# A change to a kernel

A Trainium2 kernel in raw Bass. Each change is traced through the code before it is run; then its result is given, and at the end why.

## The inputs

From the reference program:

~~~python
D_MODEL = 1024
BATCH = 1
SEQ = 256
DEPTH = 1
DEC_BATCH = 8
DEC_SEQ = 8
PAST_LEN = 2048
PAGE_SIZE = 128
HEAD_DIM = 64
MIX_WIDTH = D_MODEL
CONV_CH = MIX_WIDTH // 4
CONV_K = 31
NSA_HEADS = MIX_WIDTH // 2 // HEAD_DIM
NSA_KV_HEADS = max(1, NSA_HEADS // 4)
GQA_GROUP = NSA_HEADS // NSA_KV_HEADS
CMP_BLOCK = 64
SEL_BLOCK = 64
N_SEL = 16
WINDOW = 512
Q_BLOCK = 64
FORCE_SCORE = 1e4
RET_HEADS = MIX_WIDTH // 4 // HEAD_DIM
RET_CHUNK = 128
N_EXPERTS = 32
TOP_K = 4
D_FF = D_MODEL
SWIGLU_LIMIT = 7.0
SWIGLU_ALPHA = 1.702
MOE_BLOCK = 128
PLE_DIM = 256
DEEPNORM_ALPHA = (2 * DEPTH) ** 0.25
DEEPNORM_BETA = (8 * DEPTH) ** -0.25
LN_EPS = 1e-5
NEG_INF = -1e30
TINY = 1e-30
COL_CONV = 2 * CONV_CH
COL_Q = NSA_HEADS * HEAD_DIM
COL_KV = 6 * NSA_KV_HEADS * HEAD_DIM
COL_GATE = 3 * NSA_HEADS
COL_RET = 4 * RET_HEADS * HEAD_DIM
IN_COLS = COL_CONV + COL_Q + COL_KV + COL_GATE + COL_RET
kernel_name = 'hybrid_conv_nsa_retention_moe_decoder_step'
~~~

The reference program's inputs, by name, type and shape:

~~~text
x_prompt: float32 [1, 256, 1024]
x_sample: float32 [8, 8, 1024]
p_prompt: float32 [1, 1, 256, 256]
p_sample: float32 [1, 8, 8, 256]
cache_nsa_kv: float32 [1, 160, 128, 4, 2, 64]
cache_win_kv: float32 [1, 8, 512, 2, 2, 64]
state_ret: float32 [1, 8, 4, 64, 64]
state_conv: float32 [1, 8, 30, 256]
page_table: int32 [8, 16]
w_in: float32 [1, 1024, 2840]
w_out: float32 [1, 1024, 1024]
conv_w: float32 [1, 31, 256]
conv_b: float32 [1, 256]
conv_ln_g: float32 [1, 256]
conv_ln_b: float32 [1, 256]
ret_norm_g: float32 [1, 256]
ln1_g: float32 [1, 1024]
ln1_b: float32 [1, 1024]
w_router: float32 [1, 1024, 32]
b_router: float32 [1, 32]
w_up: float32 [1, 32, 1024, 2048]
b_up: float32 [1, 32, 2048]
w_down: float32 [1, 32, 1024, 1024]
b_down: float32 [1, 32, 1024]
w_ple: float32 [1, 256, 1024]
w_plg: float32 [1, 1024, 1024]
ln2_g: float32 [1, 1024]
ln2_b: float32 [1, 1024]
~~~

## The kernel

This version passes the check below. Parts that the changes do not touch are left out, as marked.

~~~python
import math
F = 4
D, NPR, NB, TS = 1024, 256, 8, 8
NSM = NB * TS
NT = NPR + NSM
KT = D // 128
HD, HEADS, KV, GQ = 64, 8, 2, 4
PAST, PAGE = 2048, 128
NPG = PAST // PAGE
WIN = 512
RH, CC, CK = 4, 256, 31
NE, TOPK, FF, PLE = 32, 4, 1024, 256
CAP = 128
ROUNDS = -(-NT // CAP)
# ... lines 15 to 17 left out
MT = [128, 128, 64]
TQ, TCK, TSK, TWK, TRQ, TRK, TA, TG, TCV, TSV, TWV, TGATE, TRV, TRG = 0, 4, 5, 6, 7, 9, 11, 13, 15, 16, 17, 18, 19, 21
NTILE = 23
def const_layout():
# ... lines 22 to 25 left out
    out, ends = {}, []
    for group in (sizes, late):
        at = 0
# ... lines 29 to 33 left out
def constants():
    import numpy as np
    lay, n, n_late, late = const_layout()
    early, retention = np.zeros((128, n), np.float32), np.zeros((128, n_late), np.float32)
# ... lines 38 to 48 left out
    b2, g, i, t = r // 64, r // 32 % 2, r // 8 % 4, r % 8
# ... lines 50 to 55 left out
    ds = q[None, :] - q[:, None]
# ... lines 57 to 74 left out
    for k in range(4):
        ok = (q[None, :] // 8 == (2 * k + b2)[:, None]) & ((q % 8)[None, :] <= t[:, None])
# ... lines 77 to 79 left out
    put("pick", np.stack([(q[:, None] == ((2 * k + b2) * 8 + t)[None, :]) * 1.0 for k in range(4)], 1))
# ... lines 81 to 89 left out
    return early, retention
def jobs():
# ... lines 92 to 118 left out
    out += [(w, m, c) for m in range(3) for c in range(2) for w in ("plg", "ple")]
    out += [("rank", m) for m in range(3)] + [("count",), ("GT",)]
    out += [("bd", m, c) for m in range(3) for c in range(2)]
    return {n: k for k, n in enumerate(out)}
def build(nc, A, O):
# ... lines 124 to 130 stand in the diff
    LAY, NCONST, NLATE, LATE = const_layout()
    TE, VE, SE, GE = nc.tensor, nc.vector, nc.scalar, nc.gpsimd
    ctx = ExitStack()
    with ctx:
        def sem(name):
# ... lines 136 to 142 stand in the diff
        top_i = ctx.enter_context(nc.sbuf_tensor("top_i", [128, 3, 8], u32))
        conv_w = ctx.enter_context(nc.sbuf_tensor("conv_w", [128, 2, CK + 1], f32))
        psum = ctx.enter_context(nc.psum_tensor("psum", [128, 8, 512], f32))
        def split(a, dims):
            if len(dims) == 1:
                return a
            names = "abcd"[:len(dims)]
# ... lines 150 to 177 stand in the diff
        def const(name, *dims):
            o, n = LAY[name]
            return split((late_sb if name in LATE else early_sb)[:, o:o + n], dims or (n,))
        ident, ones = const("ident"), const("ones")
        rc = Cut(R0, M0)
# ... lines 183 to 185 left out
        xT = Cut(M0, X0).take(KT, NT)
        mixT = Cut(M0, X0).take(KT, NT)
        hT = mixT
        xc = Cut(X0, SIZE)
        w_in = Cut(X0 + 3 * 1024, SIZE).take(4, KT, 128)
        win = xc.take(4, 2, 512)
        PT = xc.take(22, 128)
        assert xc.at <= X0 + 3072 + 4096
        xc.at = X0 + 3072 + 4096
        convP, convS, convY = xc.take(2, CK - 1 + NPR), xc.take(2, NB, CK - 1 + TS), xc.take(2, NT)
        vecs = xc.take(3, CC)
        cm, vcr = xc.take(NB, 2, 32), xc.take(2, 128)
        pc2 = Cut(X0, X0 + 3072 + 4096)
# ... lines 199 to 201 left out
        v_wide = Cut(X0, X0 + 2048).take(RH, NB, 64)
# ... lines 203 to 212 left out
        su = Cut(U0 + 11 * NT, C0)
        S, Qbd, Vnew = su.take(2688), su.take(NB, 64), su.take(128)
        ru = Cut(U0 + 11 * NT, C0)
# ... lines 216 to 218 left out
        conv_t = Cut(C0 - NPR, C0).take(NPR)
        assert ru.at <= C0 - NPR and su.at <= C0 - NPR
        acc = Cut(U0, C0).take(3, D)
        h = Cut(U0 + 3 * D, C0).take(3, D)
        ln = Cut(R0, M0).take(4, D)
        ec = Cut(X0, SIZE)
        wr, br, pT = ec.take(KT, NE), ec.take(NE), ec.take(2, NT)
        bup = ec.take(NE, 16)
        NI = ROUNDS * NE
        rank_all, gate_all = ec.take(3, NI + 8), ec.take(3, NI + 8)
        Mk, G = ec.take(3, NE), ec.take(3, NE)
        lg, etmp, top8, idxf, g4 = ec.take(NE), ec.take(NE), ec.take(8), ec.take(8), ec.take(8)
# ... lines 231 to 243 stand in the diff
        batch_means = sem("batch_means")
        conv_in, vec_in, wout_in, plg_in, ple_in = sem("conv_in"), sem("vec_in"), sem("wout_in"), sem("plg_in"), sem("ple_in")
        sin_in, xrow_in, ln1_in, ln2_in, moe_in = sem("sin_in"), sem("xrow_in"), sem("ln1_in"), sem("ln2_in"), sem("moe_in")
        vnew_in = sem("vnew_in")
        conv_e, conv_ready = sem("conv_e"), sem("conv_ready")
        gsig_ready, qbd_ready = sem("gsig_ready"), sem("qbd_ready")
        means_ready, cmp_max, cmp_exp, pcm_ready = sem("means_ready"), sem("cmp_max"), sem("cmp_exp"), sem("pcm_ready")
        pgc_ready = sem("pgc_ready")
        s_max, s_exp, s_fac, s_scaled = sem("s_max"), sem("s_exp"), sem("s_fac"), sem("s_scaled")
        pmean_ready, pc_max, pc_exp, pc_ready = sem("pmean_ready"), sem("pc_max"), sem("pc_exp"), sem("pc_ready")
        p_max, p_exp, p_fac, p_scaled = sem("p_max"), sem("p_exp"), sem("p_fac"), sem("p_scaled")
        kd_ready, qd_ready, rets_ready = sem("kd_ready"), sem("qd_ready"), sem("rets_ready")
        ret_e, ret_done, convn_in, conv_sig, mix_ready = sem("ret_e"), sem("ret_done"), sem("convn_in"), sem("conv_sig"), sem("mix_ready")
# ... lines 257 to 263 stand in the diff
        y_stored, var_ready, std_ready = sem("y_stored"), sem("var_ready"), sem("std_ready")
        y_ready, scattered, added, y_out = sem("y_ready"), sem("scattered"), sem("added"), sem("y_out")
        rows_out, states_out, wincopy_out, conv_out = sem("rows_out"), sem("states_out"), sem("wincopy_out"), sem("conv_out")
        dve_step, act_step, pool_step, dve_loop, dve_tail = sem("dve_step"), sem("act_step"), sem("pool_step"), sem("dve_loop"), sem("dve_tail")
        def bank(job):
            return JOB[job] % 8
        def ps(job):
            return psum[:, bank(job), :]
        def full(eng, job):
            eng.wait_ge(bank_full[bank(job)], JOB[job] // 8 + 1)
# ... lines 274 to 278 left out
        def steps(eng, s, start=0):
            n = [0]
            def seen(ins):
                n[0] += 1
                ins.then_inc(s, 1)
# ... lines 284 to 289 stand in the diff
        @block.sync
        def _(sp):
            sp.dma_start(page_ids[:, :], A["page_table"]).then_inc(ids_in, 16)
            page_regs = [sp.alloc_register(f"page{n}") for n in range(4)]
            def page_value(reg):
                return sp.snap(reg, min_val=0, max_val=A["pages"].shape[0] - 1)
            def page_loads(b, dst, part, here):
                with sp.Fori(0, NPG // 4) as k:
                    sp.load(page_regs, page_ids[0:1, bass.ds(k * 4 + b * NPG, 4)])
                    pages = [page_value(reg) for reg in page_regs]
                    for n, page in enumerate(pages):
                        sp.dma_start(dst[:, bass.ds(k * 1024 + n * 256, 256)],
                                     A["pages"][bass.ds(page, 1), :, part * 256:part * 256 + 256].rearrange("a p n -> (a p) n")).then_inc(here, 16)
            def cmp_load(b):
                if b >= 2:
                    sp.wait_ge(batch_means, b - 1)
                page_loads(b, cmp_slot[:, b % 2].rearrange("p a b c -> p (a b c)"), 0, cmp_here[b % 2])
            def sel_load(b):
                if b >= 4:
# ... lines 309 to 315 stand in the diff
            for b in (0, 1):
                cmp_load(b)
            for b in (0, 1):
                sel_load(b)
# ... lines 320 to 324 left out
            sp.dma_start(late_sb, A["late"]).then_inc(late_in, 16)
            sp.dma_start(s_in, A["state_ret"]).then_inc(sin_in, 16)
            sp.dma_start(w_ple, A["w_ple"]).then_inc(ple_in, 16)
# ... lines 328 to 330 left out
            sp.dma_start(w_out, A["w_out"]).then_inc(wout_in, 16)
            full(sp, ("o", 3))
            sp.dma_start(w_plg, A["w_plg"]).then_inc(plg_in, 16)
# ... lines 334 to 342 left out
            sp.dma_start(pT, A["pT"]).then_inc(moe_in, 16)
            sp.dma_start(bup, A["b_up"]).then_inc(moe_in, 16)
            sp.dma_start(bdn[0:NE, :], A["b_down"]).then_inc(moe_in, 16)
            up = A["w_up"].rearrange("e (k p) n -> e k p n", p=128)
# ... lines 347 to 382 stand in the diff
                return TE.matmul(out, lhsT, rhs, start=start, stop=stop, skip_group_check=True)
            def turn(out, in_):
                return TE.transpose(out, in_, ident[0:in_.shape[0], 0:in_.shape[0]])
            def close(ins, job):
                ins.then_inc(bank_full[bank(job)], 1)
            def tok(m):
                return slice(m * 128, m * 128 + MT[m])
            pe.wait_ge(x_in, 16)
            for j in range(NTILE):
# ... lines 392 to 394 left out
                for k in range(KT):
                    last = mm(ps(job)[:, 0:NT], w_in[:, j % 4, k], xT[:, k], k == 0, k == KT - 1)
# ... lines 397 to 411 left out
            for p in range(4):
                last = mm(ps(("gates",))[:, 24 * p:24 * p + 24], const("pick", 4, 128)[0:64, p], gsig[0:64, 2], True, True)
# ... lines 414 to 416 left out
            half = [slice(b2 * 64, b2 * 64 + 64) for b2 in range(2)]
            def sample_cmp(p):
                job = ("sc", p)
                open_bank(pe, job)
                for b2 in range(2):
                    last = mm(ps(job)[half[b2], 0:32], Qbd[:, 2 * p + b2], cm[:, 2 * p + b2, 0], True, True)
                close(last, job)
            def sample_values(p):
                job = ("vc", p)
                open_bank(pe, job)
                for b2 in range(2):
                    last = turn(ps(job)[0:32, b2 * 128:b2 * 128 + 128], cm[:, 2 * p + b2, 1])
                close(last, job)
            def sample_importance(p):
# ... lines 431 to 433 left out
                close(mm(ps(job)[:, 0:32], const("headsum"), pcm, True, True), job)
            def sample_scores(p):
                for c in range(6):
                    job = ("sw", p, c)
                    open_bank(pe, job)
                    for b2 in range(2):
                        b = 2 * p + b2
                        pe.wait_ge(sel_here[b % 4], 16 * 17 * (b // 4 + 1))
                        if c == 0:
                            last = mm(ps(job)[half[b2], :], Qbd[:, b], win[:, b % 4, 0], True, True)
                        elif c == 1:
                            mm(ps(job)[half[b2], 0:64], Qbd[:, b], uT[:, TWK, NPR:NT], True, True)
# ... lines 446 to 452 stand in the diff
                out = ps(job)[:, cols]
# ... lines 454 to 460 stand in the diff
            sample_cmp(0)
            sample_importance(0)
            sample_values(0)
            for p in range(4):
# ... lines 465 to 494 left out
            def prompt_scores(qi, hh):
                i, g = hh % 4, hh // 4
                gp = slice(g * 64, g * 64 + 64)
# ... lines 498 to 501 left out
                mm(ps(job)[:, 0:Kq], q, uT[gp, TSK, 0:Kq], True, True)
                close(mm(ps(job)[:, 256:256 + Kq], q, uT[gp, TWK, 0:Kq], True, True), job)
            for qi in range(2):
                for g in range(2):
                    job = ("pc", qi, g)
                    open_bank(pe, job)
                    gp = slice(g * 64, g * 64 + 64)
                    for i in range(4):
                        last = mm(ps(job)[:, 4 * i:4 * i + 4], uT[gp, TQ + i, qi * 128:qi * 128 + 128], cmp_p[gp, 0], True, True)
# ... lines 511 to 616 left out
            for m in range(3):
# ... lines 618 to 620 left out
                for k in range(4):
                    src = (convR if k < 2 else retR)[0:MT[m], m, (k % 2) * 128:(k % 2) * 128 + 128]
# ... lines 623 to 638 left out
            for m in range(3):
                for c in range(2):
                    job = ("hT", m, c)
                    open_bank(pe, job)
                    pe.wait_ge(h_ready, m + 1)
# ... lines 644 to 667 left out
            for m in range(3):
                job = ("rank", m)
                open_bank(pe, job)
                for j in range(m + 1):
                    w = const("lower") if j == m else ones
                    last = mm(ps(job)[0:MT[m], 0:NE], w[0:MT[j], 0:MT[m]], Mk[0:MT[j], j], j == 0, j == m)
# ... lines 674 to 676 left out
            for j in range(3):
                last = mm(ps(job)[:, 0:NE], ones[0:MT[j], :], Mk[0:MT[j], j], j == 0, j == 2)
# ... lines 679 to 681 left out
            for m in range(3):
                last = turn(ps(job)[0:NE, tok(m)], G[0:MT[m], m])
            close(last, job)
            freed(pe, ("GT",))
            for m in range(3):
                for c in range(2):
                    job = ("bd", m, c)
                    open_bank(pe, job)
                    close(mm(ps(job)[0:MT[m], :], GTs[0:NE, tok(m)], bdn[0:NE, c * 512:c * 512 + 512], True, True), job)
            for job in list(JOB)[-8:]:
                freed(pe, job)
            def gather(i1):
                pe.wait_ge(P_ready, i1)
                for k in range(KT):
                    if k == 4:
                        pe.wait_ge(PGT_ready, i1)
                    for m in range(3):
                        last = mm(psum[:, 6 + k // 4, (k % 4) * CAP:(k % 4 + 1) * CAP], h[0:MT[m], m, k * 128:k * 128 + 128],
                                  P[0:MT[m], m], m == 0, m == 2)
                last.then_inc(gathered, 1)
            def scatter(i):
                pe.wait_ge(y_ready, i + 1)
                pe.wait_ge(PGT_ready, i + 1)
                for n in range(6):
# ... lines 706 to 708 left out
                    mm(psum[:, 6 + c, :], PGT[0:CAP, m * 128:m * 128 + 128], y[0:CAP, c * 512:c * 512 + 512], True, True)\
                        .then_inc(scattered, 1)
            gather(1)
            n_ready = items_ready
            pe.wait_ge(n_ready, 1)
            n_items = pe.value_load(items_i[0:1, 0:1], min_val=NE, max_val=NI)
            with pe.Fori(0, ROUNDS) as r:
                with pe.If(n_items > r * NE):
# ... lines 717 to 730 stand in the diff
                        for m in range(3):
                            last = turn(psum[:, 7, tok(m)], PG[0:MT[m], m])
                        last.then_inc(PG_turned, 1)
                        pe.wait_ge(hu_ready, i * 4 + 4)
                        for half_ in range(2):
                            for s in range(2):
                                for j in range(4 * half_, 4 * half_ + 4):
                                    cols = hu[:, 2 * j * 128 + s:2 * (j + 1) * 128:2]
# ... lines 739 to 754 stand in the diff
            seen = steps(act, act_step)
            def root(n, v):
                act.wait_ge(var_ready, n + 1)
                SE.activation(v, v, ACT.Sqrt).then_inc(std_ready, 1)
            def take(job, *pairs):
                full(act, job)
                for dst, src in pairs:
                    last = SE.activation(dst, src, ACT.Copy)
                last.then_inc(bank_free[bank(job)], 1)
# ... lines 764 to 772 left out
            for j in range(NTILE):
                full(act, ("proj", j))
                scale = 0.125 if j in (TQ, TQ + 1, TQ + 2, TQ + 3, TRK, TRK + 1) else 1.0
                SE.activation(uT[:, j], ps(("proj", j))[:, 0:NT], ACT.Copy, scale=scale).then_inc(bank_free[bank(("proj", j))], 1)
# ... lines 777 to 780 left out
            SE.activation(uT[:, TG:TG + 2], uT[:, TG:TG + 2], ACT.Sigmoid).then_inc(conv_e, 1)
            for m in range(3):
# ... lines 783 to 787 left out
                SE.activation(gsig[0:M, m], gateR[0:M, m], ACT.Sigmoid).then_inc(gsig_ready, 1)
# ... lines 789 to 792 left out
            act.dma_start(Vnew[0:64], kvR[0:64, 2, 5]).then_inc(vnew_in, 16)
            act.dma_start(Vnew[64:128], kvR[0:64, 2, 3]).then_inc(vnew_in, 16)
            def exp_s(p, n):
                a, b = ((0, 576), (576, 2688))[n]
                act.wait_ge(s_max, 2 * p + n + 1)
                SE.activation(S[:, a:b], S[:, a:b], ACT.Exp, bias=nmx[:, n + 1:n + 2],
                              accum_out=sums[:, n + 1:n + 2]).then_inc(s_exp, 1)
            def scale_s(p, n):
                a, b = ((0, 576), (576, 2688))[n]
                act.wait_ge(s_fac, 2 * p + n + 1)
                SE.activation(S[:, a:b], S[:, a:b], ACT.Copy, scale=fac[:, n + 1:n + 2]).then_inc(s_scaled, 1)
            for p in range(4):
                exp_s(p, 0)
                act.wait_ge(cmp_max, p + 1)
                SE.activation(st, st, ACT.Exp, bias=nmx[:, 0:1], accum_out=sums[:, 0:1]).then_inc(cmp_exp, 1)
# ... lines 808 to 818 left out
            SE.activation(pcs, pcs, ACT.Exp).then_inc(pc_exp, 1)
            def soften(m):
                Kq = 128 * (m // 8 + 1)
                for b2 in range(2):
                    act.wait_ge(p_max, 2 * m + b2 + 1)
                    SE.activation(Sp[:, m % 4, b2, 0:Kq], Sp[:, m % 4, b2, 0:Kq], ACT.Exp, bias=nmxp[:, m % 4, b2:b2 + 1],
                                  accum_out=sump[:, m % 4, b2:b2 + 1]).then_inc(p_exp, 1)
            def scale_p(m):
                act.wait_ge(p_fac, m + 1)
                Kq = 128 * (m // 8 + 1)
                for b2 in range(2):
                    last = SE.activation(Sp[:, m % 4, b2, 0:Kq], Sp[:, m % 4, b2, 0:Kq], ACT.Copy, scale=facp[:, m % 4, b2:b2 + 1])
# ... lines 831 to 845 left out
            SE.activation(sig[:, 0:2], rgR[:, 0:2], ACT.Sigmoid).then_inc(ret_e, 1)
            SE.activation(sig[0:64, 2], rgR[0:64, 2], ACT.Sigmoid).then_inc(ret_e, 1)
# ... lines 848 to 851 left out
            for m in range(3):
                act.wait_ge(convn_in, m + 1)
                M = MT[m]
                SE.activation(sig[0:M, m], convR[0:M, m], ACT.Sigmoid).then_inc(conv_sig, 1)
            for m in range(3):
                root(6 + m, rstd2[0:MT[m]])
            for m in range(3):
                M = MT[m]
                act.wait_ge(top_ready, m + 1)
                SE.activation(g4[0:M, 0:4], top8[0:M, 0:4], ACT.Exp, bias=r1[0:M, 0:1], accum_out=r1[0:M, 1:2]).then_inc(top_exp, 1)
            for m in range(3):
                M = MT[m]
                for c in range(2):
                    job = ("plg", m, c)
                    full(act, job)
                    if m or c:
                        freed(act, ("ple", m, 0) if c else ("ple", m - 1, 1))
# ... lines 869 to 875 stand in the diff
            with act.Fori(0, ROUNDS) as r:
# ... lines 877 to 893 stand in the diff
        @block.vector
        def _(dve):
            seen = steps(dve, dve_step)
            def take(job, *pairs):
                full(dve, job)
                for dst, src in pairs:
                    last = VE.tensor_copy(dst, src)
                last.then_inc(bank_free[bank(job)], 1)
                freed(dve, job)
# ... lines 903 to 908 left out
            def normed(seen, src, dst, n, width, mvt, stt, rs):
                for k in range(n):
                    w = width // n
                    seen(VE.bn_stats(stt[:, k], src[:, k * w:(k + 1) * w]))
                seen(VE.bn_aggr(mvt, stt[:, 0:n]))
                inverse_root(seen, rs, mvt[:, 1:2])
                seen(VE.tensor_scalar(dst, src, mvt[:, 0:1], rs, SUB, MUL))
# ... lines 916 to 918 left out
            def cache_means(b):
                dve.wait_ge(cmp_here[b % 2], 16 * NPG * (b // 2 + 1))
                for kind in range(2):
                    last = VE.tensor_reduce(cm[:, b, kind].rearrange("p (a b) -> p a b", b=2),
                                            cmp_slot[:, b % 2, :, kind].rearrange("p a (b s) -> p a b s", b=2), AX, ADD)
# ... lines 924 to 933 left out
            VE.tensor_tensor(convP[:, :, CK - 1:], uT[:, TA:TA + 2, 0:NPR], uT[:, TG:TG + 2, 0:NPR], MUL)
            for k in range(2):
                last = VE.tensor_tensor(convS[:, k, :, CK - 1:], uT[:, TA + k, NPR:NT].rearrange("p (b t) -> p b t", t=TS),
                                        uT[:, TG + k, NPR:NT].rearrange("p (b t) -> p b t", t=TS), MUL)
# ... lines 938 to 964 left out
            def add_bias(p):
                if p:
                    full(dve, ("pt", p - 1, 5))
                for c in range(6):
# ... lines 969 to 974 left out
                    else:
                        at = 640 + 512 * (c - 2)
# ... lines 977 to 1022 left out
            for p in range(4):
# ... lines 1024 to 1034 left out
                src = ps(("o", p))[:, 0:128].rearrange("p (b g i t) -> p b g i t", b=2, g=2, i=4)
# ... lines 1036 to 1076 left out
            VE.tensor_tensor(pcs, pcs, mc8.unsqueeze(2).to_broadcast([128, 16, 4]), SUB).then_inc(pc_max, 1)
# ... lines 1078 to 1199 left out
            dve.wait_ge(states_out, 32)
            for m in range(3):
# ... lines 1202 to 1210 left out
                VE.tensor_tensor(h[0:M, m], h[0:M, m], ln[0:M, 1], ADD).then_inc(h_ready, 1)
            dve.wait_ge(h_ready, 3)
# ... lines 1213 to 1219 left out
            for m in range(3):
                M, job = MT[m], ("router", m)
                full(dve, job)
                VE.tensor_tensor(lg[0:M], ps(job)[0:M, 0:NE], br[0:M], ADD).then_inc(bank_free[bank(job)], 1)
# ... lines 1224 to 1227 left out
                VE.tensor_scalar(r1[0:M, 0:1], top8[0:M, 0:1], -1.0, None, MUL).then_inc(top_ready, 1)
# ... lines 1229 to 1242 left out
            for m in range(3):
                M = MT[m]
                for c in range(2):
                    cols = slice(c * 512, c * 512 + 512)
                    freed(dve, ("plg", m, c))
                    s = sg[0:M, 0:512]
                    job = ("ple", m, c)
# ... lines 1250 to 1256 left out
            for m in range(3):
                M, job = MT[m], ("rank", m)
                full(dve, job)
                VE.scalar_tensor_tensor(out=lg[0:M], in0=ps(job)[0:M, 0:NE], scalar=1e4, in1=Mk[0:M, m], op0=ADD, op1=MUL)\
                    .then_inc(bank_free[bank(job)], 1)
                freed(dve, job)
                for r in range(ROUNDS):
                    VE.tensor_scalar(rank_all[0:M, m, r * NE:(r + 1) * NE], lg[0:M], -1e4 - CAP * r, None, ADD)
                    last = VE.tensor_copy(gate_all[0:M, m, r * NE:(r + 1) * NE], G[0:M, m])
# ... lines 1266 to 1268 left out
            VE.tensor_reduce(r1[:, 3:4], ps(job)[:, 0:NE], AX, MAXOP).then_inc(bank_free[bank(job)], 1)
            freed(dve, job)
            seen(VE.tensor_scalar(lg[:, 0:ROUNDS], const("iota")[:, 0:ROUNDS], float(CAP), r1[:, 3:4], MUL, ALU.is_lt))
            seen(VE.tensor_reduce(r1[:, 4:5], lg[:, 0:ROUNDS], AX, ADD))
            seen(VE.tensor_scalar(r1[:, 4:5], r1[:, 4:5], float(NE), None, MUL))
            VE.tensor_copy(items_i[0:1, 0:1], r1[0:1, 4:5]).then_inc(items_ready, 1)
            take(("GT",), (GTs[0:NE], ps(("GT",))[0:NE, 0:NT]))
# ... lines 1276 to 1283 left out
            def choose(seen, out, i, gated):
                for m in range(3):
                    M = MT[m]
                    if gated:
                        last = VE.tensor_scalar(out[0:M, m, 0:CAP], const("iota")[0:M], rank_all[0:M, m, bass.ds(i, 1)],
                                                gate_all[0:M, m, bass.ds(i, 1)], ALU.is_equal, MUL)
                    else:
                        last = VE.tensor_scalar(out[0:M, m], const("iota")[0:M], rank_all[0:M, m, bass.ds(i, 1)],
                                                None, ALU.is_equal)
                return last
# ... lines 1294 to 1299 stand in the diff
            def add_item(i, n):
                m, c = n // 2, n % 2
                dve.wait_ge(scattered, i * 6 + (n + 1))
                a = acc[0:MT[m], m, c * 512:c * 512 + 512]
                VE.tensor_tensor(a, a, psum[0:MT[m], 6 + c, :], ADD).then_inc(added, 1)
            with dve.Fori(0, ROUNDS) as r:
                with dve.If(n_items > r * NE):
                    with dve.Fori(0, NE) as e:
                        i = r * NE + e
                        lseen = steps(dve, dve_loop, i * LINKS)
# ... lines 1310 to 1317 stand in the diff
                            g_t, u_t = (psum[:, 2 * half_ + s, :].rearrange("p (j n) -> p j n", j=4) for s in range(2))
                            gate, up_, sg_ = gg[:, js], uu[:, js], act_sb[:, js]
                            dve.wait_ge(hu_turned, i * 2 + (half_ + 1))
                            lseen(VE.tensor_tensor(gate, g_t, bias[:, 0, js].unsqueeze(2).to_broadcast([128, 4, CAP]), ADD))
                            VE.tensor_scalar(gate, gate, LIMIT, None, ALU.min).then_inc(g_ready, 1)
                            lseen(VE.tensor_tensor(up_, u_t, bias[:, 1, js].unsqueeze(2).to_broadcast([128, 4, CAP]), ADD))
                            lseen(VE.tensor_scalar(up_, up_, LIMIT, -LIMIT, ALU.min, MAXOP))
# ... lines 1325 to 1330 stand in the diff
                add_item(n_items, n)
            tail = steps(dve, dve_tail)
            dve.wait_ge(added, n_items * 6 + 6)
            for m in range(3):
                M = MT[m]
                a = acc[0:M, m]
                normed(tail, a, a, 2, D, mv2[0:M], stats2[0:M], rstd2[0:M])
# ... lines 1338 to 1340 left out
        def _(pool):
# ... lines 1342 to 1346 left out
            for k in range(2):
                parts = [(convY[:, k, 0:NPR], conv_t, lambda t, k=k: convP[:, k, t:t + NPR]),
                         (convY[:, k, NPR:NT].rearrange("p (b t) -> p b t", t=TS),
                          conv_t[:, 0:NSM].rearrange("p (b t) -> p b t", t=TS), lambda t, k=k: convS[:, k, :, t:t + TS])]
                for dst, tmp, src in parts:
                    seen(GE.tensor_scalar(dst, src(0), conv_w[:, k, 0:1], conv_w[:, k, CK:CK + 1], MUL, ADD))
                    for t in range(1, CK):
                        seen(GE.tensor_scalar(tmp, src(t), conv_w[:, k, t:t + 1], None, MUL))
                        seen(GE.tensor_tensor(dst, dst, tmp, ADD))
            pool.dma_start(O["conv_p"], convP[:, :, NPR:NPR + CK - 1]).then_inc(conv_out, 16)
# ... lines 1357 to 1365 left out
            for b in range(NB):
                rows = kvR[b * TS:(b + 1) * TS, 2, 4:6].rearrange("p a b -> p (a b)")
                pool.dma_start(O["win_s"][b, WIN - TS:WIN], rows).then_inc(rows_out, 16)
            freed(pool, ("rS", 1))
            pool.dma_start(O["ret_p"], S2).then_inc(states_out, 16)
# ... lines 1371 to 1376 stand in the diff
            pool.wait_ge(conv_out, 48)
            pool.wait_ge(wincopy_out, 16)
            pool.wait_ge(rows_out, 16 * 13)
            pool.wait_ge(states_out, 32)
            pool.wait_ge(y_stored, 48)
    return nc
def lay_out(x):
# ... lines 1384 to 1386 left out
    rows = np.concatenate([a["x_prompt"].reshape(NPR, D), a["x_sample"].reshape(NSM, D)])
    pr = np.concatenate([a["p_prompt"].reshape(NPR, PLE), a["p_sample"].reshape(NSM, PLE)])
    w = a["w_in"][0]
    at = {}
    o = 0
    for name, n in (("a", 256), ("g", 256), ("q", 512), ("kv", 768), ("gate", 24), ("rq", 256), ("rk", 256), ("rv", 256), ("rg", 256)):
        at[name] = w[:, o:o + n]
        o += n
    q = at["q"].reshape(D, KV, GQ, HD)
    kv = at["kv"].reshape(D, 6, 128)
    cols = [q[:, :, i].reshape(D, 128) for i in range(4)] + [kv[:, 0], kv[:, 2], kv[:, 4]]
    cols += [at["rq"], at["rk"], at["a"], at["g"], kv[:, 1], kv[:, 3], kv[:, 5], at["gate"], np.zeros((D, 104), w.dtype), at["rv"], at["rg"]]
    cols = np.concatenate(cols, 1)
    assert cols.shape == (D, NTILE * 128)
    w_in = cols.reshape(KT, 128, NTILE, 128).transpose(2, 1, 0, 3)
# ... lines 1402 to 1407 left out
    wo = a["w_out"][0]
    att = wo[256:768].reshape(KV, GQ, HD, D).transpose(1, 0, 2, 3).reshape(512, D)
# ... lines 1410 to 1414 left out
    early, late = constants()
    cw = np.concatenate([a["conv_w"][0], a["conv_b"][0][None]])
    out = dict(
        xT=ktiles(c(rows.T)), pT=ktiles(c(pr.T)), x_rows=rows, w_in=w_in, pages=pages.reshape(len(cache), 128, 512),
        windows=windows, cache_win=wk.reshape(NB, WIN, 256), page_table=a["page_table"].reshape(1, -1),
        w_out=ktiles(wo), w_plg=ktiles(a["w_plg"][0]), w_ple=ktiles(a["w_ple"][0]), w_router=ktiles(a["w_router"][0]),
        b_router=spread(a["b_router"][0]), b_down=a["b_down"][0], w_up=a["w_up"][0], w_down=a["w_down"][0],
        b_up=a["b_up"][0].reshape(NE, 8, 128, 2).transpose(2, 0, 3, 1).reshape(128, NE, 16),
# ... lines 1423 to 1427 left out
        early=early, late=late)
# ... lines 1429 to 1431 left out
def kernel(**inputs):
# ... lines 1433 to 1438 left out
    A = {k: nc.dram_tensor(f"in_{k}", v.shape, mybir.dt.from_np(v.dtype), kind="ExternalInput").ap() for k, v in arrays.items()}
# ... lines 1440 to 1451 left out
~~~

## The check

Each version is built for the chip and then run in the instruction-level simulator with its race detector on. The run must end, and the outputs must be finite and agree with the reference within bounds. A version can fail by a data race, a semaphore race, a deadlock, NaN or inf, wrong values, a read of memory that it has not written, or a refusal by the build. The simulator fills memory that was never written with NaN and refuses most reads of bytes that still belong to an earlier tile.

## Change 1, to the kernel above

~~~diff
--- before.py
+++ after.py
@@ -124,7 +124,7 @@
     from contextlib import ExitStack
     import concourse.bass as bass
     from concourse import mybir
-    f32, i32, u32 = mybir.dt.float32, mybir.dt.int32, mybir.dt.uint32
+    f32, f32r, i32, u32 = mybir.dt.float32, mybir.dt.float32r, mybir.dt.int32, mybir.dt.uint32
     ALU, ACT, AX = mybir.AluOpType, mybir.ActivationFunctionType, mybir.AxisListType.X
     MUL, ADD, SUB, MAXOP = ALU.mult, ALU.add, ALU.subtract, ALU.max
     JOB = jobs()
@@ -136,7 +136,13 @@
             return ctx.enter_context(nc.semaphore(name))
         def many(name, n):
             return [sem(f"{name}{k}") for k in range(n)]
-        SIZE = 52960
+        SLOT = 2048
+        SIZE = 52960 - 8 * SLOT
+        with nc.sbuf_tensor("early", [128, 8 * SLOT], f32) as early_part:
+            pass
+        w_hi = ctx.enter_context(nc.sbuf_tensor("w_hi", [128, 3, SLOT], f32r))
+        w_lo = ctx.enter_context(nc.sbuf_tensor("w_lo", [128, 3, SLOT], f32r))
+        x_split = ctx.enter_context(nc.sbuf_tensor("x_split", [128, 4, 8 * CAP], f32r))
         arena = ctx.enter_context(nc.sbuf_tensor("arena", [128, SIZE], f32))
         page_ids = ctx.enter_context(nc.sbuf_tensor("page_ids", [1, NB * NPG], i32))
         items_i = ctx.enter_context(nc.sbuf_tensor("items_i", [1, 1], i32))
@@ -150,28 +156,28 @@
             return a.rearrange(f"p ({' '.join(names)}) -> p {' '.join(names)}",
                                **{x: d for x, d in zip(names, dims)})
         class Cut:
-            def __init__(self, at, end):
-                self.at, self.end = at, end
+            def __init__(self, at, end, of=None):
+                self.at, self.end, self.of = at, end, arena if of is None else of
             def take(self, *dims):
-                a = arena[:, self.at:self.at + math.prod(dims)]
+                a = self.of[:, self.at:self.at + math.prod(dims)]
                 self.at += math.prod(dims)
                 assert self.at <= self.end, (dims, self.at, self.end)
                 return split(a, dims)
-        SLOT = 2048
-        U0 = 12 * SLOT
+        U0 = 4 * SLOT
         C0 = U0 + NTILE * NT
         R0 = C0 + NCONST
         M0 = R0 + 3 * (768 + 24 + 768)
         X0 = M0 + KT * NT
-        wslot = Cut(0, U0).take(12, SLOT)
-        sel_slot = Cut(0, 8 * SLOT).take(4, NPG, 2, 128)
-        cmp_slot = Cut(8 * SLOT, U0).take(2, NPG, 2, 128)
-        w_out = Cut(0, 4 * SLOT).take(KT, D)
-        w_plg = Cut(4 * SLOT, 8 * SLOT).take(KT, D)
-        w_ple = Cut(8 * SLOT, 9 * SLOT).take(2, D)
-        late_sb = arena[:, 9 * SLOT:9 * SLOT + NLATE]
+        ec0 = Cut(0, 8 * SLOT, early_part)
+        slots01, slots23 = Cut(0, U0).take(2, NPG, 2, 128), ec0.take(2, NPG, 2, 128)
+        sel_slot = [slots01[:, 0], slots01[:, 1], slots23[:, 0], slots23[:, 1]]
+        cmp_slot = ec0.take(2, NPG, 2, 128)
+        w_out = Cut(0, U0).take(KT, D)
+        w_plg = Cut(0, 4 * SLOT, early_part).take(KT, D)
+        w_ple = Cut(4 * SLOT, 5 * SLOT, early_part).take(2, D)
+        late_sb = early_part[:, 5 * SLOT:5 * SLOT + NLATE]
         assert NLATE <= 2 * SLOT
-        retc = Cut(11 * SLOT, 12 * SLOT)
+        retc = Cut(7 * SLOT, 8 * SLOT, early_part)
         s_in, q_wide = retc.take(2, NB, 64), retc.take(2, NB, 64)
         uT = Cut(U0, C0).take(NTILE, NT)
         early_sb = arena[:, C0:C0 + NCONST]
@@ -231,13 +237,16 @@
         r1 = ec.take(8)
         stats2, mv2, rstd2 = ec.take(2, 6), ec.take(2), ec.take(1)
         P, PG, PGT = ec.take(3, CAP), ec.take(3, CAP), ec.take(384)
-        xg, hu, y = ec.take(KT, CAP), ec.take(2 * FF), ec.take(D)
+        hu, y = ec.take(2 * FF), ec.take(D)
         gg, uu = ec.take(8, CAP), ec.take(8, CAP)
         act_sb = Cut(U0 + 6 * D, C0).take(8, CAP)
+        chunk_in = [arena[:, k * SLOT:(k + 1) * SLOT] for k in range(4)] + [arena[:, R0:R0 + SLOT], arena[:, M0:M0 + SLOT]]
+        assert SLOT <= KT * NT and SLOT == 2 * D
         bdn = hu[:, 0:D]
         sg = hu[:, D:2 * D]
         GTs = y[:, 0:NT]
         assert ec.at <= SIZE
+        x_hi, x_lo, act_hi, act_lo = (x_split[:, k].rearrange("p (k n) -> p k n", k=8) for k in range(4))
         bank_full, bank_free = many("bank_full", 8), many("bank_free", 8)
         const_in, late_in, x_in, ids_in = sem("const_in"), sem("late_in"), sem("x_in"), sem("ids_in")
         w_in_here, cmp_here, sel_here = many("w_in_here", 4), many("cmp_here", 2), many("sel_here", 4)
@@ -257,7 +266,8 @@
         states_ready = sem("states_ready")
         h_ready, top_ready, top_exp, sig_e = sem("h_ready"), sem("top_ready"), sem("top_exp"), sem("sig_e")
         mask_ready, G_ready, items_ready, rank_ready = sem("mask_ready"), sem("G_ready"), sem("items_ready"), sem("rank_ready")
-        w_here, w_used = many("w_here", 12), many("w_used", 12)
+        w_here, hi_ready, lo_ready, lo_ready2, chunk_used = many("w_here", 6), sem("hi_ready"), sem("lo_ready"), sem("lo_ready2"), sem("chunk_used")
+        xlo_ready, act_hi_ready, act_lo_ready = sem("xlo_ready"), sem("act_hi_ready"), sem("act_lo_ready")
         P_ready, PG_ready, gathered, xg_ready = sem("P_ready"), sem("PG_ready"), sem("gathered"), sem("xg_ready")
         up_done, hu_ready, PG_turned, PGT_ready = sem("up_done"), sem("hu_ready"), sem("PG_turned"), sem("PGT_ready")
         hu_turned, g_ready, e_ready, act_ready = sem("hu_turned"), sem("g_ready"), sem("e_ready"), sem("act_ready")
@@ -284,6 +294,7 @@
                 eng.wait_ge(s, start + n[0])
             seen.count = n
             return seen
+        DVE_COLS = 3 * SLOT // 4
         CONV_STEPS = 2 * 2 * (1 + 2 * (CK - 1))
         NSLOPE = [-(2.0 ** -(hh + 1)) for hh in range(HEADS)]
         block = ctx.enter_context(nc.Block())
@@ -309,7 +320,7 @@
                     full(sp, ("o", (b - 4) // 2))
                 elif b == 3:
                     full(sp, ("proj", NTILE - 1))
-                page_loads(b, sel_slot[:, b % 4].rearrange("p a b c -> p (a b c)"), 1, sel_here[b % 4])
+                page_loads(b, sel_slot[b % 4].rearrange("p a b c -> p (a b c)"), 1, sel_here[b % 4])
                 sp.dma_start(win[:, b % 4], A["windows"][b]).then_inc(sel_here[b % 4], 16)
             sp.dma_start(early_sb, A["early"]).then_inc(const_in, 16)
             sp.wait_ge(ids_in, 16)
@@ -347,36 +358,30 @@
             down = A["w_down"].rearrange("e (k a p) n -> e k p a n", p=128, a=2)
             def weights(e, c):
                 if c < 8:
-                    src = up[e, c] if isinstance(e, int) else up[bass.ds(e, 1), c].rearrange("e p n -> (e p) n")
-                    return sp.dma_start(wslot[:, c], src).then_inc(w_here[c], 16)
-                dst = wslot[:, c].rearrange("p (a n) -> p a n", a=2)
-                src = down[e, c - 8] if isinstance(e, int) else down[bass.ds(e, 1), c - 8].rearrange("e p a n -> (e p) a n")
-                return sp.dma_start(dst, src).then_inc(w_here[c], 16)
+                    dst, src = chunk_in[c % 6], up[e, c] if isinstance(e, int) else up[bass.ds(e, 1), c].rearrange("e p n -> (e p) n")
+                else:
+                    dst = chunk_in[c % 6].rearrange("p (a n) -> p a n", a=2)
+                    src = down[e, c - 8] if isinstance(e, int) else down[bass.ds(e, 1), c - 8].rearrange("e p a n -> (e p) a n")
+                sp.dma_start(dst, src).then_inc(w_here[c % 6], 16)
             full(sp, ("wo", 2, 1))
             for c in range(4):
                 weights(0, c)
-            full(sp, ("plg", 2, 1))
-            for c in range(4, 8):
-                weights(0, c)
-            sp.wait_ge(states_out, 16 * 2)
+            sp.wait_ge(h_ready, 3)
+            weights(0, 4)
             full(sp, ("ple", 2, 1))
-            for c in range(8, 12):
-                weights(0, c)
-            def item_loads(i, e):
-                for c in range(12):
-                    if c == 7:
-                        sp.wait_ge(up_done, i * 4)
-                    else:
-                        sp.wait_ge(w_used[c], i)
-                    weights(e, c)
+            weights(0, 5)
+            def item_loads(i, e, e_next):
+                for c in range(6, 18):
+                    sp.wait_ge(lo_ready, i * 12 + (c + 1))
+                    sp.wait_ge(lo_ready2, i * 12 + (c + 1))
+                    weights(e if c < 12 else e_next, c % 12)
             sp.wait_ge(items_ready, 1)
             n_items = sp.value_load(items_i[0:1, 0:1], min_val=NE, max_val=NI)
-            with sp.Fori(1, NE) as e:
-                item_loads(e, e)
-            with sp.Fori(1, ROUNDS) as r:
+            with sp.Fori(0, ROUNDS) as r:
                 with sp.If(n_items > r * NE):
-                    with sp.Fori(0, NE) as e:
-                        item_loads(r * NE + e, e)
+                    with sp.Fori(0, NE - 1) as e:
+                        item_loads(r * NE + e, e, e + 1)
+                    item_loads(r * NE + (NE - 1), NE - 1, 0)
         @block.tensor
         def _(pe):
             def mm(out, lhsT, rhs, start, stop):
@@ -446,7 +451,7 @@
                             last = mm(ps(job)[half[b2], 64:128], Qbd[:, b], uT[:, TSK, NPR:NT], True, True)
                         else:
                             q = 4 * (c - 2)
-                            last = mm(ps(job)[half[b2], :], Qbd[:, b], sel_slot[:, b % 4, q:q + 4, 0], True, True)
+                            last = mm(ps(job)[half[b2], :], Qbd[:, b], sel_slot[b % 4][:, q:q + 4, 0], True, True)
                     close(last, job)
             def sample_output(p, b2):
                 job, cols, b = ("o", p), half[b2], 2 * p + b2
@@ -454,7 +459,7 @@
                 mm(out, vcr[0:32, b2], PT[0:32, 21, cols], True, False)
                 for t in range(21):
                     v = (win[:, b % 4, 1, t * 128:t * 128 + 128] if t < 4 else
-                         Vnew if t == 4 else sel_slot[:, b % 4, t - 5, 1])
+                         Vnew if t == 4 else sel_slot[b % 4][:, t - 5, 1])
                     last = mm(out, v, PT[:, t, cols], False, t == 20)
                 return last
             sample_scores(0)
@@ -717,14 +722,19 @@
                     with pe.Fori(0, NE) as e:
                         i = r * NE + e
                         pe.wait_ge(xg_ready, i + 1)
+                        pe.wait_ge(xlo_ready, i + 1)
                         for k in range(KT):
-                            pe.wait_ge(w_here[k], i * 16 + 16)
+                            pe.wait_ge(hi_ready, i * 12 + (k + 1))
+                            for n, x in [(n, x) for x in (x_hi, x_lo) for n in range(4)]:
+                                mm(psum[0:CAP, n, :], x[:, k], w_hi[:, k % 3, n * 512:n * 512 + 512], k == 0 and x is x_hi, False)
+                            pe.wait_ge(lo_ready, i * 12 + (k + 7))
                             for n in range(4):
-                                last = mm(psum[0:CAP, n, :], xg[:, k], wslot[:, k, n * 512:n * 512 + 512], k == 0, k == KT - 1)
-                                if k == KT - 1:
+                                if n == 3:
+                                    pe.wait_ge(lo_ready2, i * 12 + (k + 7))
+                                last = mm(psum[0:CAP, n, :], x_hi[:, k], w_lo[:, k % 3, n * 512:n * 512 + 512], False, k == KT - 1)
+                                if k == KT - 1 and n < 3:
                                     last.then_inc(up_done, 1)
-                            if k < KT - 1:
-                                last.then_inc(w_used[k], 1)
+                            last.then_inc(chunk_used, 1)
                         scatter(i)
                         pe.wait_ge(added, i * 6 + 6)
                         pe.wait_ge(PG_ready, i + 1)
@@ -739,16 +749,22 @@
                                     last = turn(psum[:, 2 * half_ + s, (j % 4) * CAP:(j % 4 + 1) * CAP], cols)
                             last.then_inc(hu_turned, 1)
                         gather(i + 2)
-                        for j in range(8):
-                            if j % 4 == 0:
-                                pe.wait_ge(act_ready, i * 2 + (j // 4 + 1))
-                            if j % 2 == 0:
-                                pe.wait_ge(w_here[8 + j // 2], i * 16 + 16)
-                            for c in range(2):
-                                at = (j % 2) * D + c * 512
-                                last = mm(psum[0:CAP, 4 + c, :], act_sb[:, j], wslot[:, 8 + j // 2, at:at + 512], j == 0, j == 7)
-                            if j % 2:
-                                last.then_inc(w_used[8 + j // 2], 1)
+                        for q in range(4):
+                            c12 = 8 + q
+                            if q % 2 == 0:
+                                pe.wait_ge(act_hi_ready, i * 2 + (q // 2 + 1))
+                                pe.wait_ge(act_lo_ready, i * 2 + (q // 2 + 1))
+                            pe.wait_ge(hi_ready, i * 12 + (c12 + 1))
+                            for a, c, x in [(a, c, x) for a in range(2) for x in (act_hi, act_lo) for c in range(2)]:
+                                mm(psum[0:CAP, 4 + c, :], x[:, 2 * q + a], w_hi[:, c12 % 3, a * D + c * 512:a * D + c * 512 + 512],
+                                   q == 0 and a == 0 and x is act_hi, False)
+                            pe.wait_ge(lo_ready, i * 12 + (c12 + 7))
+                            for a, c in ((0, 0), (0, 1), (1, 0), (1, 1)):
+                                if (a, c) == (1, 1):
+                                    pe.wait_ge(lo_ready2, i * 12 + (c12 + 7))
+                                last = mm(psum[0:CAP, 4 + c, :], act_hi[:, 2 * q + a],
+                                          w_lo[:, c12 % 3, a * D + c * 512:a * D + c * 512 + 512], False, q == 3 and a == 1)
+                            last.then_inc(chunk_used, 1)
             scatter(n_items)
         @block.scalar
         def _(act):
@@ -869,7 +885,15 @@
                     SE.activation(sg[0:M, 0:512], ps(job)[0:M], ACT.Sigmoid).then_inc(bank_free[bank(job)], 1)
             def gathered_copy(i1):
                 act.wait_ge(gathered, i1)
-                SE.activation(xg.rearrange("p (a k) n -> p a (k n)", a=2), psum[:, 6:8, :], ACT.Copy).then_inc(xg_ready, 1)
+                SE.activation(x_hi.rearrange("p (a k) n -> p a (k n)", a=2), psum[:, 6:8, :], ACT.Copy).then_inc(xg_ready, 1)
+            def high(i, c):
+                act.wait_ge(w_here[c % 6], i * 32 + (c // 6 * 16 + 16))
+                act.wait_ge(chunk_used, i * 12 + (c + 1))
+                SE.activation(w_hi[:, c % 3], chunk_in[c % 6], ACT.Copy).then_inc(hi_ready, 1)
+            act.wait_ge(states_out, 32)
+            full(act, ("ple", 2, 1))
+            for c in range(3):
+                high(0, c)
             gathered_copy(1)
             act.wait_ge(items_ready, 1)
             n_items = act.value_load(items_i[0:1, 0:1], min_val=NE, max_val=NI)
@@ -877,17 +901,29 @@
                 with act.If(n_items > r * NE):
                     with act.Fori(0, NE) as e:
                         i = r * NE + e
+                        for c in range(3, 10):
+                            high(i, c)
                         for n in range(4):
-                            act.wait_ge(up_done, i * 4 + (n + 1))
-                            SE.activation(hu[0:CAP, n * 512:n * 512 + 512], psum[0:CAP, n, :], ACT.Copy).then_inc(hu_ready, 1)
+                            if n < 3:
+                                act.wait_ge(up_done, i * 3 + (n + 1))
+                            else:
+                                act.wait_ge(chunk_used, i * 12 + (KT + 3))
+                            last = SE.activation(hu[0:CAP, n * 512:n * 512 + 512], psum[0:CAP, n, :], ACT.Copy)
+                            last.then_inc(hu_ready, 1)
+                        high(i, 10)
                         act.wait_ge(PG_turned, i + 1)
                         SE.activation(PGT[0:CAP, 0:NT], psum[0:CAP, 7, 0:NT], ACT.Copy).then_inc(PGT_ready, 1)
                         for half_ in range(2):
                             act.wait_ge(g_ready, i * 2 + (half_ + 1))
                             js = slice(4 * half_, 4 * half_ + 4)
                             SE.activation(act_sb[:, js], gg[:, js], ACT.Sigmoid, scale=SALPHA).then_inc(e_ready, 1)
+                        for half_ in range(2):
+                            act.wait_ge(act_ready, i * 2 + (half_ + 1))
+                            js = slice(4 * half_, 4 * half_ + 4)
+                            SE.activation(act_hi[:, js], act_sb[:, js], ACT.Copy).then_inc(act_hi_ready, 1)
                         gathered_copy(i + 2)
-                        act.wait_ge(w_used[11], i + 1)
+                        for c in range(11, 15):
+                            high(i, c)
                         SE.activation(y[0:CAP].rearrange("p (c n) -> p c n", c=2), psum[0:CAP, 4:6, :], ACT.Copy).then_inc(y_ready, 1)
             for m in range(3):
                 root(9 + m, rstd2[0:MT[m]])
@@ -1294,6 +1330,19 @@
             choose(seen, P, 0, False).then_inc(P_ready, 1)
             VE.memset(y[0:CAP], 0.0).then_inc(y_ready, 1)
             VE.memset(PGT[0:CAP], 0.0).then_inc(PGT_ready, 1)
+            VE.memset(r1[:, 6:7], 0.0).then_inc(chunk_used, 3)
+            VE.memset(r1[:, 7:8], 0.0).then_inc(lo_ready, 6)
+            def low(i, c):
+                dve.wait_ge(hi_ready, i * 12 + (c + 1))
+                VE.tensor_tensor(w_lo[:, c % 3, 0:DVE_COLS], chunk_in[c % 6][:, 0:DVE_COLS], w_hi[:, c % 3, 0:DVE_COLS].bitcast(f32), SUB)\
+                    .then_inc(lo_ready, 1)
+            def gathered_low(i1):
+                dve.wait_ge(xg_ready, i1)
+                VE.tensor_tensor(x_lo.rearrange("p (a k) n -> p a (k n)", a=2), psum[:, 6:8, :],
+                                 x_hi.rearrange("p (a k) n -> p a (k n)", a=2).bitcast(f32), SUB).then_inc(xlo_ready, 1)
+            for c in range(3):
+                low(0, c)
+            gathered_low(1)
             dve.wait_ge(items_ready, 1)
             n_items = dve.value_load(items_i[0:1, 0:1], min_val=NE, max_val=NI)
             LINKS = 8
@@ -1310,8 +1359,11 @@
                         dve.wait_ge(gathered, i + 1)
                         choose(lseen, PG, i, True).then_inc(PG_ready, 1)
                         choose(lseen, P, i + 1, False).then_inc(P_ready, 1)
+                        for c in range(3, 10):
+                            low(i, c)
                         for n in range(6):
                             add_item(i, n)
+                        low(i, 10)
                         bias = bup[:, bass.ds(e, 1)].rearrange("p a (s j) -> p (a s) j", s=2)
                         for half_ in range(2):
                             js = slice(4 * half_, 4 * half_ + 4)
@@ -1325,6 +1377,13 @@
                             lseen(VE.scalar_tensor_tensor(out=up_, in0=up_, scalar=1.0, in1=gate, op0=ADD, op1=MUL))
                             dve.wait_ge(e_ready, i * 2 + (half_ + 1))
                             VE.tensor_tensor(sg_, up_, sg_, MUL).then_inc(act_ready, 1)
+                        for half_ in range(2):
+                            js = slice(4 * half_, 4 * half_ + 4)
+                            dve.wait_ge(act_hi_ready, i * 2 + (half_ + 1))
+                            VE.tensor_tensor(act_lo[:, js], act_sb[:, js], act_hi[:, js].bitcast(f32), SUB).then_inc(act_lo_ready, 1)
+                        gathered_low(i + 2)
+                        for c in range(11, 15):
+                            low(i, c)
                         assert lseen.count[0] == LINKS
             dve.wait_ge(added, n_items * 6)
             for n in range(6):
@@ -1371,6 +1430,20 @@
             freed(pool, ("rS_s", 0))
             freed(pool, ("rS_s", 1))
             pool.dma_start(O["ret_s"], s_in).then_inc(states_out, 16)
+            GE.memset(conv_t[:, NPR - 1:NPR], 0.0).then_inc(lo_ready2, 6)
+            def low(i, c):
+                pool.wait_ge(hi_ready, i * 12 + (c + 1))
+                GE.tensor_tensor(w_lo[:, c % 3, DVE_COLS:], chunk_in[c % 6][:, DVE_COLS:], w_hi[:, c % 3, DVE_COLS:].bitcast(f32), SUB)\
+                    .then_inc(lo_ready2, 1)
+            for c in range(3):
+                low(0, c)
+            pool.wait_ge(items_ready, 1)
+            n_items = pool.value_load(items_i[0:1, 0:1], min_val=NE, max_val=NI)
+            with pool.Fori(0, ROUNDS) as r:
+                with pool.If(n_items > r * NE):
+                    with pool.Fori(0, NE) as e:
+                        for c in range(3, 15):
+                            low(r * NE + e, c)
             for m in range(3):
                 pool.wait_ge(y_out, m + 1)
                 pool.dma_start(O["y"][m * 128:m * 128 + MT[m]], acc[0:MT[m], m]).then_inc(y_stored, 16)
~~~

### Trace

1. Hunks in order.
- `f32r` is named.
- `SIZE` drops by 8·2048. `early_part` [128,16384] f32 is opened and closed at once. `w_hi`, `w_lo` [128,3,2048] and `x_split` [128,4,1024], all f32r, follow.
- `Cut` gets `of`. `U0` = 8192. `sel_slot` 2–3, `cmp_slot`, `w_plg`, `w_ple`, `late_sb` and `retc` move to `early_part`.
- `xg` goes. `chunk_in` has six landing slots: arena 0..8192, R0 and M0. `x_hi`, `x_lo`, `act_hi`, `act_lo` are views of `x_split`.
- New semaphores: `hi_ready`, `lo_ready`, `lo_ready2`, `chunk_used`, `xlo_ready`, `act_hi_ready`, `act_lo_ready`. `w_used` goes.
- SP: loads into `chunk_in[c % 6]`, new waits, reshaped loops.
- PE: `sel_slot` indexing; three f32r passes for up (banks 0–3) and down (banks 4–5).
- ACT: `high`, `x_hi`, `act_hi`.
- DVE: seeds, `low` on columns 0:1536, `x_lo`, `act_lo`.
- Pool: seed, `low` on columns 1536:2048, its own loop.

2. Space. `w_hi`, `w_lo` and `x_split` hold 6144+6144+4096 = 16384 words, the size of the freed `early_part`. With the arena's 36576 words the sum is 52960, as before. If the freed range is reused, the bytes of `early_part` are:
- `w_hi` 0..6144, over `w_plg`.
- `w_lo` 6144..12288, over the end of `w_plg`, `w_ple` and `late_sb`.
- `x_split` 12288..16384, over the end of `late_sb` and `retc`.

The allocator is not printed. Whether the builder accepts use of `early_part` after its `with` ends is not shown, and the Trainium skill does not say.

3. First writes over old tenants.
- ACT waits `states_out` 32 and `full(act, ("ple", 2, 1))` before `high(0, c)`. `plg` and `ple` jobs alternate with ("ple",2,1) last, and the Trainium skill, TensorE: Matmul & The Clock Gate, states that matmuls complete in program order. So `w_plg`, `w_ple` and `s_in` are finished by then.
- `low` waits on `hi_ready`, and `x_hi` follows on ACT, so both inherit this order.
- `chunk_in[4]` at R0 overlays `ln` rows 0–1 and waits `h_ready` 3, raised by the add that reads `ln[0:M, 1]`.
- `chunk_in[5]` overlays `hT` and waits ("ple",2,1). The router reads of `hT` are left out, though ACT's `top_ready` code stands before `plg`.
- `ln` rows 2–3 end at R0+4096, inside R0..M0 (4680), and are untouched by a 2048-word slot.

4. Seeds. `chunk_used` starts at 3, and `lo_ready` and `lo_ready2` at 6. Global chunk g = 12i+c.
- `high(g)` waits `chunk_used` ≥ g+1, that is g−2 chunks used. Chunk g−3 shared slot c%3, so this is the right reuse.
- It also waits `w_here[c%6]` ≥ 32i+16(c//6)+16. For i=0, c=12 the value is 48 on slot 0, the third load (chunks 0, 6, 12).
- `low(g)` waits `hi_ready` g+1. `high(g)` already implies that PE left `w_lo` slot c%3.
- PE waits `lo_ready` 12i+k+7 = 6+g+1, which is correct. Columns 0:1536 cover n=0..2, and n=3 waits `lo_ready2`. In down, (0,0), (0,1) and (1,0) end at 1536, and (1,1) waits `lo_ready2`.

5. SP. Loading chunk g waits `lo_ready` ≥ g+1, meaning g−5 lows done, chunk g−6 included, on both DVE and Pool. That chunk was the slot's last tenant. The last item, N−1, loads up to g = 12N+5, which needs 12N lows; 12N+3 exist. Chunks 12N+3..12N+5 are loaded and never consumed. No engine waits for those completions, and they overwrite arena 6144.., R0 and M0. `acc` starts at U0 and is not hit. The final norm's `ln` rows are in lines left out. The SP wait `h_ready` after rows 0–1 suggests a split of the rows, but this is not confirmed. The dropped SP wait on `states_out` guarded `retc`, which ACT now guards.

6. Deadlock, item 0.
- ACT `high(0,3..9)` needs chunks 0..6 used. Chunk 7 needs `high(7)`, which needs chunk 4, and so the chain advances.
- `hu` n=3 waits `chunk_used` 11 = 3+8. `up_done` now counts 3 per item.
- DVE runs `low(3..9)`, then `add_item`, while PE's `scatter(0)` follows chunk 7.
- `high(10)` needs chunk 7, then `low(10)` runs.
- ACT `act_hi` needs `act_ready`, and DVE `act_lo` needs `act_hi_ready`.
- `gathered_copy(2)` needs `gather(2)`, which PE issues before down. It needs `P_ready` 2, raised early.
- `high(11)` needs chunk 8 and `high(14)` needs `chunk_used` 15, that is chunk 11. This replaces `w_used[11]` before the `y` copy.

No cycle appears, and the last item's `high(11..14)` have their loads.

7. Can two engines read one PSUM bank together? `gathered_low` reads banks 6–7 after `xg_ready`. The next ACT access to bank 7 is the `PGT` copy, after `PG_turned`. PE writes 6–7 again in `scatter(i)`, after `pe.wait_ge(xlo_ready, i + 1)` at the loop head. Inside the loop this is closed.

8. After the loop. `scatter(n_items)` waits `y_ready` N+1 and `PGT_ready` N+1, and writes banks 6–7. DVE's `gathered_low(N+1)` reads those banks, and PE never waits `xlo_ready` N+1. Is there an indirect order? PE's down chunk 11 waits `lo_ready` for `low(N−1, 11)`, which DVE issues after `gathered_low`. The Trainium skill, PSUM — Partial Sum Buffer, gives the VectorE queue as strict FIFO. The increment fires on the later instruction's completion, and the earlier read precedes it on the same in-order datapath. This order holds.

9. Reuse of the split buffers.
- `x_hi` rewrite: ACT waits `gathered` i+2, and `gather(i+2)` comes after up on PE. DVE's earlier read of `x_hi` came before `xlo_ready`, which PE waited on.
- `x_lo` rewrite follows `xg_ready`.
- `act_hi` for item i+1: ACT already waited on down(i) through `high(i,14)`. `act_lo` follows it.
- `act_sb`: the Sigmoid of i+1 overwrites what DVE's `act_lo(i)` read, ordered by `g_ready` from later DVE work.
- The old `w_used[11]` role for banks 4–5 lies in scatter's `y_ready` wait, before down(i+1).

10. Seed increments as semaphore hazards. DVE adds 3 to `chunk_used` while ACT waits 1, 2 and 3. PE's increments come only after `hi_ready`, hence after the seed. `lo_ready` 6 is added at once, and the first wait is 7. Each wait has a single meaning.

11. Pool seed. `GE.memset(conv_t[:, NPR - 1:NPR], 0.0)` writes arena word C0−1, which is the last word of `uT` tile 22, token 319. `act_sb` spans U0+6144..+7168 and `conv_t` starts at U0+7104, so word U0+7359 lies outside it. Tile 22 is rg, and its reader is the row transpose on PE. Pool has passed `freed(pool, ("rS_s", 1))`, a job that comes later, though the job order is in lines left out. `r1[:, 6:8]` lies in `ec`, already in use by DVE; printed lines use columns 0–4.

12. Legality and values. ACT, DVE and Pool write f32r into SBUF, and every matmul operand comes from a rounding producer. No DMA targets f32r, which the Trainium skill, DMA: Bandwidth & Descriptors, marks as a cast. Pool's operands are all SBUF, and DVE has one PSUM input. `start` is set once per bank. The sum hi·hi + lo·hi + hi·lo omits only lo·lo. All 128 rows of banks 6–7 are written by `gather`.

13. Weighing. No printed line gives a certain fault. The open points are aliasing of a freed tensor, unawaited tail loads, and the unseen `ln` rows. The riskiest access is `gathered_low(N+1)` against `scatter(n_items)`, closed through PE's `lo_ready` wait for chunk 11. The forecast is a pass, with a reported race as the likeliest alternative.

Verdict before the run: it passes the check (chance of passing: 62 in 100).

### Result

The version failed with a semaphore race.

~~~text
SemaphoreRace: The program ends on core 0 but no engine of the core is ordered after these semaphore increments. Wait for each on core 0 before the program ends (a plain Pool drain also waits for Pool's own DMAs):
  semaphore $183 w_here3: SP (I-1470) (incremented it to 1040)
  semaphore $184 w_here4: SP (I-1475) (incremented it to 1040)
  semaphore $185 w_here5: SP (I-1480) (incremented it to 1040)
~~~

## Trying a fix

Step 5 of the trace found this: its unawaited loads are the last increments on `w_here3`, `w_here4` and `w_here5`. With 32 items each reaches 32·32 + 16 = 1040. A repair needs one wait per slot for that total, after SP's loop where no other work is held up.

~~~diff
--- before.py
+++ after.py
@@ -383,4 +383,6 @@
                         item_loads(r * NE + e, e, e + 1)
                     item_loads(r * NE + (NE - 1), NE - 1, 0)
+            for k in range(3, 6):
+                sp.wait_ge(w_here[k], n_items * 32 + 16)
         @block.tensor
         def _(pe):
~~~

Each item loads every slot twice and the prologue once, so `n_items * 32 + 16` is exactly reachable and leaves no load outstanding. Slots 0 to 2 are already awaited by the last `high(i, 12)` to `high(i, 14)`. SP has nothing left to do, so no deadlock arises. The remaining risk is a check that runs only after this one, such as the comparison of values; `ln` rows 2 and 3 lie clear of the tail load at R0. Chance of passing: 88 in 100.

The patched version passed the check.

The run confirms that the three final waits close the reported race and that SP reaches them; the version was not run on a chip. The patch cures the fault, because SP stays until the data of the last loads has landed. It gives up no overlap, since SP has no work left there. The three useless loads remain. The same waits could stand after the loop on ACT, which already waits for these semaphores in `high`.

## Why change 1 failed

The rule comes from the message: before the program ends, some engine must be ordered after each DMA's final increment. Before the change, PE's wait on `w_here[...]` for `i * 16 + 16` met each weight load, and nothing was loaded past the last item. No printed line reads the bytes of the three loads afterwards. Whether an early end would do harm on a chip was not tested.

The trace in hindsight. Step 5 had the fault in hand, but then tested only which bytes the loads overwrite, as if an unawaited DMA were harmless when nobody reads its destination. Step 10 checked that each wait has one meaning, but not that each final increment has a wait. Step 13 then wrongly said "No printed line gives a certain fault" and left the tail loads as an open point, though they are issued on every schedule.

The highest wait shows the gap: for slots 3 to 5 it is the one in `high` for c = 9 to 11 of the last item, 31·32 + 16 + 16 = 1024, one load short. The closing waits on Pool, `conv_out` through `y_stored`, show the kernel awaiting its output DMAs before it ends.

Step 8 goes beyond the fact that it cites: a strict FIFO queue gives the order of issue, and the order of completion is the step's own inference. The patched version keeps those lines and passed, which settles nothing about the chip. Step 9 misplaces the old `w_used[11]` wait. On ACT it held the `y` copy until the down matmuls were done, a role that step 6 rightly gives to `high(14)`; scatter's `y_ready` wait orders the `y` copy before the next down matmuls.

To carry over. When a change makes a load loop prefetch ahead into the next item, compare each DMA semaphore's final count with the highest value any engine waits for. Before the program ends, some engine must be ordered after the completion of loads issued past the last item (for Pool's own DMAs a plain Pool drain also serves), even if nothing reads their data.
